# A change to a kernel

A Trainium2 kernel in Tile. Each change is traced through the code before it is run; then its result is given, and at the end why.

## The inputs

From the reference program:

~~~python
D_MODEL = 1024
BATCH = 1
SEQ = 256
DEPTH = 2
N_MIXERS = 2
SB_HEADS = 16
SB_HEAD_DIM = D_MODEL // SB_HEADS
Q_BLOCK = 128
D_RNN = (D_MODEL * 5) // 4
LRU_BLOCKS = 10
LRU_BLOCK_W = D_RNN // LRU_BLOCKS
CONV_W = 4
LRU_C = 8.0
D_FF = ((8 * D_MODEL // 3 + 127) // 128) * 128
N_SUB = 3
MACARON_W = 0.5
EPS = 1e-6
N_SB_LAYERS = (DEPTH + 1) // 2
N_LRU_LAYERS = DEPTH // 2
kernel_name = "hybrid_stickbreak_rglru_macaron_adaln"
_drawn_inputs = setup_inputs
def setup_inputs(seed: int = 0) -> dict:
    key = jax.random.key(seed)
    ks = jax.random.split(key, 24)
    D = D_MODEL
    f32 = jnp.float32
    nrm = lambda k, shape, s: jax.random.normal(k, shape, f32) * s
    x = nrm(ks[0], (BATCH, SEQ, D), 1.0)
    c = nrm(ks[1], (BATCH, D), 1.0)
    mod_w = nrm(ks[2], (DEPTH, D, N_SUB * 3 * D), 0.2 * D ** -0.5)
    mod_b = nrm(ks[3], (DEPTH, N_SUB * 3 * D), 0.05)
    norm_g = 1.0 + nrm(ks[4], (DEPTH, N_SUB, D), 0.02)
    ffn_w_gu = nrm(ks[5], (DEPTH, 2, D, 2 * D_FF), D ** -0.5)
    ffn_w_down = nrm(ks[6], (DEPTH, 2, D_FF, D), D_FF ** -0.5)
    sb_w_qkv = nrm(ks[7], (N_SB_LAYERS, D, 3 * D), D ** -0.5)
    sb_w_o = nrm(ks[8], (N_SB_LAYERS, D, D), D ** -0.5)
    lru_w_in = nrm(ks[9], (N_LRU_LAYERS, D, 2 * D_RNN), D ** -0.5)
    lru_conv_w = nrm(ks[10], (N_LRU_LAYERS, CONV_W, D_RNN), CONV_W ** -0.5)
    lru_conv_b = nrm(ks[11], (N_LRU_LAYERS, D_RNN), 0.02)
    lru_w_r = nrm(ks[12], (N_LRU_LAYERS, LRU_BLOCKS, LRU_BLOCK_W, LRU_BLOCK_W), LRU_BLOCK_W ** -0.5)
    lru_b_r = nrm(ks[13], (N_LRU_LAYERS, D_RNN), 0.1)
    lru_w_i = nrm(ks[14], (N_LRU_LAYERS, LRU_BLOCKS, LRU_BLOCK_W, LRU_BLOCK_W), LRU_BLOCK_W ** -0.5)
    lru_b_i = nrm(ks[15], (N_LRU_LAYERS, D_RNN), 0.1)
    a_c = jax.random.uniform(ks[16], (N_LRU_LAYERS, D_RNN), f32, 0.9, 0.999)
    a0 = a_c ** (1.0 / LRU_C)
    lru_lambda = jnp.log(a0) - jnp.log1p(-a0)
    lru_w_out = nrm(ks[17], (N_LRU_LAYERS, D_RNN, D), D_RNN ** -0.5)
    final_norm_g = 1.0 + nrm(ks[18], (D,), 0.02)
    return {"x": x, "c": c, "mod_w": mod_w, "mod_b": mod_b, "norm_g": norm_g,
            "ffn_w_gu": ffn_w_gu, "ffn_w_down": ffn_w_down,
            "sb_w_qkv": sb_w_qkv, "sb_w_o": sb_w_o,
            "lru_w_in": lru_w_in, "lru_conv_w": lru_conv_w, "lru_conv_b": lru_conv_b,
            "lru_w_r": lru_w_r, "lru_b_r": lru_b_r, "lru_w_i": lru_w_i, "lru_b_i": lru_b_i,
            "lru_lambda": lru_lambda, "lru_w_out": lru_w_out, "final_norm_g": final_norm_g}
def setup_inputs(seed=0):
    import zlib
    import numpy as np
    out = dict(_drawn_inputs(seed))
    spreads = {}
    factors = {'lru_b_r': 8.0, 'lru_b_i': 3.405, 'final_norm_g': 2.909}
    for name, (base, spread) in spreads.items():
        noise = np.random.default_rng([zlib.crc32(name.encode()), seed]).standard_normal(out[name].shape)
        drawn = base * np.exp(spread * noise) if base else spread * noise
        out[name] = __import__('jax').numpy.asarray(drawn.astype(out[name].dtype))
    for name, factor in factors.items():
        out[name] = (out[name] * factor).astype(out[name].dtype)
    return out
~~~

## The kernel

This version passes the check below. Parts that the changes do not touch are left out, as marked.

~~~python
from contextlib import ExitStack
import concourse.bass as bass
import concourse.tile as tile
from concourse import mybir
from concourse._compat import with_exitstack
F32 = mybir.dt.float32
F32R = mybir.dt.float32r
BF16 = mybir.dt.bfloat16
AF = mybir.ActivationFunctionType
ALU = mybir.AluOpType
PSUM = bass.MemoryType.PSUM
P = 128
T = 256
TX = T + 2
D = 1024
KD = D // P
DFF = 2816
NF = DFF // P
DR = 1280
NR = DR // P
NB = NR // 2
S = 384
EPS = 1e-6
NEG = -1e30
LRU_C = 8.0
MAC = 0.5
CH = 2048
HALF = 1024
SQ = 8
NFIRST = 2
LAT0, RATE0, RATE = 950.0, 390.0, 360.0
SMALL = (1, 7)
NA = 2
HXPAD, HKPAD, ARPAD = 112, 16, 176
KICKS = (2, 3, 7, 9, 11, 15, 19)
OFF_NG = 0
OFF_MB = OFF_NG + 6 * KD
OFF_FG = OFF_MB + 2 * 9 * KD
OFF_CW = OFF_FG + KD
OFF_CB = OFF_CW + 4 * NR
OFF_BR = OFF_CB + NR
OFF_BI = OFF_BR + NR
OFF_LAM = OFF_BI + NR
NPAR = OFF_LAM + NR
NP0 = OFF_MB + 3 * KD
TABLES = {
    "silu": "silu_and_others",
    "sqrt": "sqrt_and_others",
    "lnexp": "natural_log_exp_and_others",
    "sig": "sigmoid_and_others",
    "exp": "exp_and_others",
    "gelu": "gelu_apprx_tanh_and_others",
}
TABLE_NS = 1283.0
CELL = P
LOOK, MARGIN = 6, 500.0
class Space:
    def __init__(self, name, cells, view, prev=()):
        self.name, self.cells, self.view, self.prev = name, cells, view, prev
        self.queue, self.head, self.live = [], 0, 0
        self.exclusive = False
        self.last = 0.0
        self.free = [0.0] * cells
    def fit(self, n):
        best = None
        for a in range(self.cells - n + 1):
            part = self.free[a : a + n]
            if None in part:
                continue
            t = max(part)
            if best is None or t < best[0]:
                best = (t, a)
        return best
    def drained(self):
        return self.head == len(self.queue) and self.live == 0
class Buf:
    def __init__(self, space=None, n=1, ap=None, name=""):
        self.space, self.n, self.fixed, self.name = space, n, ap, name
        self.at, self.uses, self.hist, self.all, self.users = None, 0, {}, [], []
    def __call__(self):
        return self.fixed if self.fixed is not None else self.space.view(self.at, self.n)
class Op:
    __slots__ = ("eng", "cost", "fn", "deps", "succ", "left", "ready", "allocs", "bufs", "table", "prio", "nominal",
                 "start", "end", "seq", "soft", "lat")
LAT = {"PE": 230.0, "ACT": 210.0, "DVE": 170.0, "DMA": 3500.0, "POOL": 200.0}
START = {"PE": 1170.0, "DVE": 2840.0, "ACT": 1960.0, "DMA": 1750.0}
SAME = {"PE": 0.0, "ACT": 140.0, "DVE": 60.0, "DMA": 0.0, "POOL": 100.0}
class Program:
    def __init__(self):
        self.ops, self.loads = [], {}
        self.pe = 0.0
    def op(self, eng, cost, fn, r=(), w=(), after=(), table=None, lat=None):
        o = Op()
        o.eng, o.cost, o.fn, o.table, o.lat = eng, cost, fn, table, lat
        o.deps, o.succ, o.allocs, o.seq = {}, [], [], len(self.ops)
        o.nominal = self.pe if eng == "PE" else None
        if eng == "PE":
            self.pe += cost
            self.last_pe = o
        bufs = set()
        for acc, write in ((r, False), (w, True)):
            for b in acc:
                b, part = b if isinstance(b, tuple) else (b, None)
                bufs.add(b)
                if write and b.space is not None and not b.hist:
                    o.allocs.append(b)
                    b.space.queue.append(b)
                parts = list(b.hist) if part is None else [part, None]
                for q in parts:
                    h = b.hist.get(q)
                    if h is None:
                        continue
                    if h[0] is not None:
                        o.deps[h[0]] = True
                    if write:
                        for x in h[1]:
                            o.deps.setdefault(x, False)
                if write:
                    if part is None:
                        b.hist = {None: [o, []]}
                    else:
                        b.hist[part] = [o, []]
                else:
                    b.hist.setdefault(part, [None, []])[1].append(o)
        for x in after:
            o.deps.setdefault(x, False)
        o.deps.pop(o, None)
        for b in bufs:
            b.uses += 1
            b.users.append(o)
            if b.space is not None and b.space.exclusive:
                for x in b.all:
                    if x.eng != eng:
                        o.deps[x] = True
                b.all.append(o)
        o.bufs = bufs
        self.ops.append(o)
        return o
    @staticmethod
    def lag(a, b, data):
        if a.eng == b.eng:
            return SAME[a.eng] if data else 0.0
        return (a.lat or LAT[a.eng]) if data else 100.0
    def schedule(self):
        ops = self.ops
        for o in ops:
            for d, data in o.deps.items():
                d.succ.append((o, data))
        spaces = {b.space for o in ops for b in o.bufs if b.space is not None}
        for o in ops:
            o.soft = []
        for sp in spaces:
            alloc = {b: o for o in ops for b in o.allocs if b.space is sp}
            j, used = 0, 0
            for i, b in enumerate(sp.queue):
                if i:
                    alloc[sp.queue[i - 1]].soft.append((alloc[b], False))
                while j < len(sp.queue) and used + sp.queue[j].n <= sp.cells:
                    used += sp.queue[j].n
                    j += 1
                if j < len(sp.queue):
                    a = alloc[sp.queue[j]]
                    for u in b.users:
                        if u.seq < a.seq:
                            u.soft.append((a, True))
                used -= b.n
        for o in reversed(ops):
            p = o.nominal if o.nominal is not None else self.pe + 1e5
            for s, data in o.succ:
                p = min(p, s.prio - o.cost - self.lag(o, s, data))
            for s, held in o.soft:
                p = min(p, s.prio - (o.cost + 100.0 if held else 0.0))
            o.prio = p
        for o in ops:
            o.left, o.ready = len(o.deps), 0.0
        free = {e: START.get(e, 0.0) for e in LAT}
        cand = {e: [] for e in LAT}
        for o in ops:
            if not o.left:
                cand[o.eng].append(o)
        table = None
        order = []
        busy, gap, loads = 0.0, None, self.loads
        late = 0.0
        queue = {e: sorted((o for o in ops if o.eng == e), key=lambda o: (o.prio, o.seq)) for e in ("ACT", "DVE")}
        head = {e: 0 for e in queue}
        for o in ops:
            o.start = None
        def guess(o, depth):
            t = 0.0
            for d, data in o.deps.items():
                if d.start is not None:
                    t = max(t, d.end + self.lag(d, o, data))
                elif depth == 0:
                    return None
                else:
                    g = guess(d, depth - 1)
                    if g is None:
                        return None
                    t = max(t, max(g, free[d.eng]) + d.cost + self.lag(d, o, data))
            return t
        def wait_for(e, t, o):
            q = queue[e]
            while head[e] < len(q) and q[head[e]].start is not None:
                head[e] += 1
            n, i = 0, head[e]
            slack = o.prio + late - t
            while n < LOOK and i < len(q):
                u = q[i]
                i += 1
                if u.start is not None:
                    continue
                n += 1
                if u is o or u.prio >= o.prio:
                    break
                g = guess(u, 3)
                if g is None or g >= t + o.cost or g <= t:
                    continue
                if u.prio + late - g < o.cost and u.prio + late - g < slack - MARGIN:
                    return g
            return None
        def possible(o):
            t = o.ready
            for b in o.allocs:
                sp = b.space
                if sp.queue[sp.head] is not b:
                    return None
                for q in sp.prev:
                    if not q.drained():
                        return None
                    t = max(t, q.last)
                f = sp.fit(b.n)
                if f is None:
                    return None
                t = max(t, f[0])
            return t
        while len(order) < len(ops):
            best, again = None, False
            for e, c in cand.items():
                ok = []
                for o in c:
                    t = possible(o)
                    if t is not None:
                        ok.append((max(t, free[e]), o))
                if not ok:
                    continue
                t0 = min(t for t, _ in ok) + 60.0
                pick = None
                for t, o in ok:
                    if t > t0:
                        continue
                    p = o.prio
                    if o.table is not None and o.table != table:
                        p += 4000.0
                    if pick is None or (p, o.seq) < pick[:2]:
                        pick = (p, o.seq, t, o)
                if e in queue:
                    g = wait_for(e, pick[2], pick[3])
                    if g is not None:
                        fits = [(o.prio, o.seq, t, o) for t, o in ok
                                if t + o.cost <= g + 100.0 and (o.table is None or o.table == table)]
                        if fits:
                            pick = min(fits, key=lambda v: v[:2])
                        else:
                            free[e] = min(g, pick[2] + 150.0)
                            again = True
                            continue
                if best is None or (pick[2], pick[0]) < best[:2]:
                    best = (pick[2], pick[0], pick[3])
            if best is None and again:
                continue
            if best is None:
                raise RuntimeError("no operation can go on")
            t, _, o = best
            cand[o.eng].remove(o)
            if o.eng == "ACT":
                if t - busy >= TABLE_NS and (gap is None or t - busy > gap[0]):
                    gap = (t - busy, o)
                if o.table is not None:
                    if o.table != table:
                        if gap is None:
# ... lines 282 to 285 left out
                busy = t + o.cost
            o.start, o.end = t, t + o.cost
            free[o.eng] = o.end
            if o.eng == "PE":
                late = t - o.nominal
            for b in o.allocs:
                sp = b.space
                sp.head += 1
                sp.live += 1
                b.at = sp.fit(b.n)[1]
                for i in range(b.at, b.at + b.n):
                    sp.free[i] = None
            for b in o.bufs:
                b.uses -= 1
                if b.uses == 0 and b.space is not None:
                    sp = b.space
                    sp.live -= 1
                    t = o.end + 120.0 if b.hist else o.end
                    b.rel = max(getattr(b, "rel", 0.0), t)
                    for i in range(b.at, b.at + b.n):
                        sp.free[i] = b.rel
                    sp.last = max(sp.last, b.rel)
                else:
                    b.rel = max(getattr(b, "rel", 0.0), o.end + 120.0)
            for s, data in o.succ:
                s.left -= 1
                s.ready = max(s.ready, o.end + self.lag(o, s, data))
                if not s.left:
                    cand[s.eng].append(s)
            order.append(o)
        return sorted(order, key=lambda o: o.start)
def c_act(n, psum=False, ptr=0):
    return (51.0 if psum else 93.0) + 0.8333 * n + 93.0 * ptr
def c_dve(n):
    return 68.0 + 1.042 * n
def c_mm(n, passes=3):
    return (432.0 if passes == 4 else 114.0 * passes) * max(n, 256) / 256
def c_dma(n, rate=RATE):
    return n * P * 4 / rate + 20.0
@with_exitstack
def trunk(ctx, tc, xT, cb, par, modw, gu0, gu, wdn, qk, wv, wo, win, wri, wout, out):
    nc = tc.nc
    act, dve, pe, pool, sp = nc.scalar, nc.vector, nc.tensor, nc.gpsimd, nc.sync
    ctx.enter_context(tc.manual_schedule())
    pr = Program()
    const = ctx.enter_context(tc.tile_pool(name="const", bufs=1))
    psum = ctx.enter_context(tc.tile_pool(name="ps", bufs=1, space=PSUM))
    def f32(ap):
        return ap.bitcast(F32)
    def ring(name, n, cols, dt=F32, pl=const, pitch=0):
        if pitch:
            whole = pl.tile([P, n * pitch], dt, tag=name, name=name)
            tiles = [whole[:, i * pitch : i * pitch + cols] for i in range(n)]
        else:
            tiles = [pl.tile([P, cols], dt, tag=f"{name}{i}", name=f"{name}{i}") for i in range(n)]
        return Space(name, n, lambda at, _: tiles[at]), tiles
# ... lines 342 to 347 left out
    const.tile([P, HXPAD], F32, tag="pad0", name="pad0")
    hxr, _ = ring("hx", 20, TX, F32R, pitch=320)
    const.tile([P, HKPAD], F32, tag="pad2", name="pad2")
# ... lines 351 to 367 left out
        def view(which):
            def v(at, n):
                enter(k)
                return phase["tiles"][which][:, at * CELL : (at + n) * CELL]
            return v
# ... lines 373 to 376 left out
    def enter(k):
        if phase["now"] == k:
            return
        assert phase["now"] == k - 1
        if phase["stack"] is not None:
            phase["stack"].close()
        st = ExitStack()
        pl = st.enter_context(tc.tile_pool(name=f"ph{k}", bufs=1, reuse_waits="tile"))
        tiles = []
        for n, c, dt in zip("rf", phases[k]["size"], (F32R, F32)):
            tiles.append(pl.tile([P, c * CELL], dt, name=f"arena{n}{k}") if c else None)
        phase.update(tiles=tiles, stack=st, now=k)
    def fixed(name, cols, dt=F32):
        return const.tile([P, cols], dt, tag=name, name=name)
# ... lines 391 to 423 left out
    def col(off, n=1):
        return pars()[:, off : off + n]
# ... lines 426 to 430 left out
    fixed("pad1", ARPAD)
    def dma(dst, src, n, w, after=(), lat=None, rate=RATE):
        return pr.op("DMA", c_dma(n, rate), lambda: sp.dma_start(dst(), src), w=w, after=after, lat=lat)
    def act_dma(dst, src, r, w, lat=2600.0):
        return pr.op("ACT", 60.0, lambda: act.dma_start(dst(), src), r, w, lat=lat)
    def A(o, i, f, n, r, w, table=None, psum=False, ptr=0, after=(), **kw):
        def fn():
            act.activation(o(), i(), f, **{k: (v() if callable(v) else v) for k, v in kw.items()})
        return pr.op("ACT", c_act(n, psum, ptr), fn, r, w, after, table)
    def V(fn, n, r, w, cost=None, ptr=0):
        return pr.op("DVE", cost or c_dve(n) + 62.0 * ptr, fn, r, w)
    def load(src, n, name, chain=None, size=HALF):
        raw = Buf(rawr, name=f"raw_{name}")
# ... lines 444 to 447 left out
        for a in range(0, n, size):
# ... lines 449 to 453 left out
            def fh(h=h, a=a, m=m):
                act.activation(h()[:, :m], raw()[:, a : a + m], AF.Copy)
            def fl(h=h, lo=lo, a=a, m=m):
                dve.tensor_tensor(lo()[:, :m], raw()[:, a : a + m], f32(h()[:, :m]), ALU.subtract)
            pr.op("ACT", c_act(m), fh, [(raw, part)], [h])
            V(fl, m, [(raw, part), h], [lo])
            res.append((h, lo))
        return res
    class Acc:
        def __init__(self, name):
            self.b = Buf(banks, name=name)
            self.started = False
        def group(self, part, o, w, wc, xs, xc, stop, parts=(None,), passes=(0, 1, 2)):
# ... lines 467 to 470 left out
            xh, xl = xs
            def fn():
                seq = ((wh, xh), (wh, xl), (wl, xh))
                for n, i in enumerate(passes):
                    u, v = seq[i]
                    pe.matmul(o(b()), wc(u()), xc(v()), start=start and n == 0, stop=stop and n == len(passes) - 1,
                              skip_group_check=True)
# ... lines 478 to 481 left out
            wr = [(b, part)] + ([(b, "start")] if start else [])
            return pr.op("PE", c_mm(n, len(passes)), fn, rd, wr)
    xs_n = [T]
    def group32(acc, part, o, w, wc, x32, xc, n, stop):
        b = acc.b
        start = not acc.started
        acc.started = True
        wb = w[0] if isinstance(w, tuple) else w
        pr.op("PE", c_mm(n, 4), lambda: pe.matmul(o(b()), wc(wb()), xc(x32()), start=start, stop=stop, skip_group_check=True),
              [w, x32] + ([] if start else [(b, "start")]), [(b, part)] + ([(b, "start")] if start else []))
    def group(acc, part, o, w, wc, xs, xc, n, stop, parts=(None,)):
        xs_n[0] = n
        return acc.group(part, o, w, wc, xs, xc, stop, parts)
    def mod_tile(l, s, w, t, after=(), lat=None, rate=RATE, raw=None):
        m = mraw[l, s, w]
        raw = raw or Buf(modr)
        load_ = dma(raw, modw[l, (s * 3 + w) * KD + t], D, [raw], after, lat, rate)
        def fn():
            dve.scalar_tensor_tensor(raw(), raw(), 1.0, cact(), ALU.mult, ALU.mult, accum_out=m()[:, t : t + 1])
        V(fn, D, [raw, cact], [raw, (m, t)])
        return load_
    def mod_final(l, s, w, t0=0, n=KD):
# ... lines 504 to 521 left out
    def add_square(gen, d):
        if d == 0:
            q = ssq[gen] = Buf(ssqr)
            A(q, x[d], AF.Square, T, [x[d]], [q])
            return
        q = Buf(sqr)
        A(q, x[d], AF.Square, T, [x[d]], [q])
        a = ssq[gen]
        if gen == "end" and d >= KD - 2:
            ssq[gen] = (a if isinstance(a, tuple) else (a,)) + (q,)
        else:
            V(lambda: dve.tensor_tensor(a(), a(), q(), ALU.add), T, [q, a], [a])
    def rstd(gen):
        qs = ssq.pop(gen)
        qs = qs if isinstance(qs, tuple) else (qs,)
        b = Buf(banks)
        for i, q in enumerate(qs):
            pr.op("PE", c_mm(T, 4), lambda i=i, q=q: pe.matmul(b()[:, :T], ones, q(), start=i == 0, stop=i == len(qs) - 1),
                  [q] + [b] * (i > 0), [b])
        r = Buf(rmsr)
        o = Buf(rstr)
        A(r, lambda: b()[:, :T], AF.Ln, T, [b], [r], table="lnexp", psum=True, ptr=1, bias=eps_t, scale=1.0 / D)
        A(o, r, AF.Exp, T, [r], [o], table="lnexp", scale=-0.5)
        return o
    def scaled(gen, d):
        gs, sh = mfin[gen + (1,)], mfin[gen + (0,)]
        hi, lo = Buf(hxr), Buf(hxr)
        gcur.setdefault(gen, []).append((hi, lo))
        c = slice(d, d + 1)
        shc = lambda: sh()[:, c].to_broadcast([P, 2])
        A(lambda: hi()[:, T:], shc, AF.Copy, 2, [(sh, d)], [(hi, 1)])
        V(lambda: dve.tensor_tensor(lo()[:, T:], shc(), f32(hi()[:, T:]), ALU.subtract), 2, [(sh, d), (hi, 1)], [(lo, 1)])
        A(lambda: hi()[:, :T], x[d], AF.Copy, T, [x[d], (gs, d)], [(hi, 0)], ptr=1, scale=lambda: gs()[:, c])
        V(lambda: dve.scalar_tensor_tensor(lo()[:, :T], x[d](), gs()[:, c], f32(hi()[:, :T]), ALU.mult, ALU.subtract), T,
          [x[d], (gs, d), (hi, 0)], [(lo, 0)], ptr=1)
    def norm_chunk(gen, d, q, plain=None):
        gs, sh = mfin[gen + (1,)], mfin[gen + (0,)]
        hp, hi, lo = Buf(hpr), Buf(hxr), Buf(hxr)
        hcur.setdefault(gen, []).append((hi, lo))
        c = slice(d, d + 1)
        V(lambda: dve.scalar_tensor_tensor(hp(), x[d](), gs()[:, c], q(), ALU.mult, ALU.mult), T, [x[d], (gs, d), q], [hp], ptr=1)
        if plain is not None:
            A(plain, hp, AF.Identity, T, [hp, (sh, d)], [plain], ptr=1, bias=lambda: sh()[:, c])
        A(lambda: hi()[:, :T], hp, AF.Identity, T, [hp, (sh, d)], [hi], ptr=1, bias=lambda: sh()[:, c])
        V(lambda: dve.scalar_tensor_tensor(lo()[:, :T], hp(), sh()[:, c], f32(hi()[:, :T]), ALU.add, ALU.subtract), T,
          [hp, (sh, d), hi], [lo], ptr=1)
    def norm(gen, q):
        for d in range(KD):
            norm_chunk(gen, d, q)
        other_copy(gen)
    def other_copy(gen, k=0):
        hi, lo = hcur[gen][k]
        h2, l2 = hkick[gen] = Buf(hkr), Buf(hkr)
        A(h2, lambda: f32(hi()[:, :T]), AF.Copy, T, [hi], [h2])
        V(lambda: dve.tensor_copy(l2(), f32(lo()[:, :T])), T, [lo], [l2])
# ... lines 577 to 582 left out
        def step(d, k):
            acc, j = place[d]
            y, yc = ys(k)
            o = lambda b: b[:, j * T : (j + 1) * T]
            if k < 2 * n32:
                c0 = (k % 2) * D + d * P
                group32(acc, j, o, ws[k], lambda u: u[:, c0 : c0 + P], y, lambda v: v[:, yc], T, False)
            else:
                group(acc, j, o, ws[k], lambda u: u[:, d * P : (d + 1) * P], y, lambda v: v[:, yc], T, k == 2 * n - 1)
        def residual(d):
            finish(gate, nxt, d, *place[d])
# ... lines 594 to 616 left out
    def finish(gate, nxt, d, acc, j):
        def fn():
            dve.scalar_tensor_tensor(x[d](), acc.b()[:, j * T : (j + 1) * T], gate()[:, d : d + 1], x[d](), ALU.mult,
                                     ALU.add)
        V(fn, T, [(acc.b, j), (gate, d), x[d]], [x[d]], ptr=1)
        add_square(nxt, d)
        if nxt != "end":
            scaled(nxt, d)
        else:
            A(x[d], x[d], AF.Copy, T, [x[d], pars], [x[d]], ptr=1, scale=lambda: col(OFF_FG + d))
# ... lines 627 to 640 left out
    def up(acc, ws, gen, kick=False, k0=0):
        first = NA if gen == (0, 0) else 0
        ks = [first] + [k for k in range(k0, KD) if k != first]
        for n, k in enumerate(ks):
            for g in range(2):
                i, c0 = (k - k0) // 4, (k - k0) % 4 * 256 + g * P
                h = hkick[gen] if kick and n == 0 else hcur[gen][k]
                group(acc, (g, 0), lambda b, g=g: b[:, g * T : (g + 1) * T], ws[i],
                      lambda u, c0=c0: u[:, c0 : c0 + P], h, lambda v: v[:, :T], T, n == len(ks) - 1)
    def kick_op(acc, j):
        b = acc.b
        pr.op("PE", 130.0, lambda: pe.matmul(b()[:, j * T : j * T + 64], zero, ident[:, :64], start=False, stop=False,
                                             skip_group_check=True), [(b, "start")], [(b, j)])
    def up_first(gen, ws, scale=(1.0, 1.0)):
# ... lines 655 to 665 left out
        def evict(i, g):
            b, t, c = accs[i][g].b, Buf(tr), Buf(bcr)
            V(lambda: dve.tensor_scalar(c()[:, :1], b()[:, T : T + 1], scale[g], None, ALU.mult), 1, [b], [c])
            V(lambda: dve.scalar_tensor_tensor(t(), b()[:, :T], scale[g], q(), ALU.mult, ALU.mult), T, [b, q], [t])
            return t, c, lambda: c()[:, :1]
# ... lines 671 to 673 left out
    def swiglu_tile(acc, y, old=None):
        b = acc.b
        sg, a = Buf(sgr), Buf(ar)
        if old is None:
            A(sg, lambda: b()[:, :T], AF.Silu, T, [(b, (0, 0))], [sg], table="silu", psum=True)
            V(lambda: dve.tensor_tensor(a(), b()[:, T:], sg(), ALU.mult), T, [(b, (1, 0)), sg], [a])
        else:
            p = old
            V(lambda: dve.tensor_tensor(p(), b(), p(), ALU.add), 2 * T, [(b, (0, 0)), (b, (1, 0)), old], [old])
            A(sg, lambda: p()[:, :T], AF.Silu, T, [old], [sg], table="silu")
            V(lambda: dve.tensor_tensor(a(), p()[:, T:], sg(), ALU.mult), T, [old, sg], [a])
        split(y, a, T)
    def split(y, a, n):
        A(y[0], a, AF.Copy, n, [a], [y[0]])
        V(lambda: dve.tensor_tensor(y[1](), a(), f32(y[0]()), ALU.subtract), n, [a, y[0]], [y[1]])
    def ffn(l, s, nxt, hook):
        j = 2 * l + (s == 2)
        R, F = new_phase(2 * NF * 2, 4 * SQ if j == 0 else 0)
        ys = []
        def tile_out():
            ys.append((Buf(R, 2), Buf(R, 2)))
            return ys[-1]
        if j == 0:
# ... lines 697 to 703 left out
            def early(k, w):
                if k == KD:
                    return
                last[:] = [mod_tile(0, 0, w, k, last, LAT0, RATE0, Buf(F, 8) if k < 2 else None)]
                m, f = mraw[0, 0, w], mfin[0, 0, w]
                mc, fc = lambda: m()[:, k : k + 1], lambda: f()[:, k : k + 1]
                if w == 0:
                    A(fc, mc, AF.Identity, 1, [(m, k), (pars, 0)], [(f, k)], ptr=1, bias=lambda: col(OFF_MB + k))
                else:
                    A(fc, mc, AF.Identity, 1, [(m, k), (pars, 0), base], [(f, k)], ptr=2, bias=lambda: base()[:, k : k + 1],
                      scale=lambda: col(OFF_NG + k))
# ... lines 715 to 731 left out
            def tiles(accs, k, ws, size, stop):
                for f in range(SQ):
                    for g in range(2):
                        i, c0 = divmod((f * 2 + g) * P, size)
                        group(accs[f], (g, 0), lambda b, g=g: b[:, g * T : (g + 1) * T], ws[i],
                              lambda u, c0=c0: u[:, c0 : c0 + P], hcur[0, 0][k], lambda v: v[:, :T], T, stop)
            def weights(src, k, rows):
                size = HALF // 2 if k in SMALL else HALF
                done = [0]
                def chain(dst, s, n, w):
                    chained(dst, s, n, w)
                    done[0] += n
                    if rows and done[0] % HALF == 0:
                        early(k + 1, 2 - done[0] // HALF)
                return load(src, CH, f"gu0_{k}", chain, size), size
# ... lines 747 to 775 left out
            def first_out(g, gr, gc, u, ur, uc):
                sg, a = Buf(sgr), Buf(ar)
                A(sg, g, AF.Silu, T, [g, gr], [sg], table="silu", ptr=1, bias=gc)
                V(lambda: dve.scalar_tensor_tensor(a(), u(), uc(), sg(), ALU.add, ALU.mult), T, [u, ur, sg], [a], ptr=1)
                split(tile_out(), a, T)
# ... lines 781 to 792 left out
    def attention(l, s, nxt, hook):
        R, F = new_phase(88, 24)
        A(lam, lambda: col(OFF_LAM, NR), AF.Abs, NR, [pars], [lam], after=[pr.last_pe])
        A(lam, lam, AF.Exp, NR, [lam], [lam], table="lnexp", scale=-1.0)
        A(lam, lam, AF.Ln, NR, [lam], [lam], table="lnexp", bias=1.0)
# ... lines 798 to 802 left out
        def v_load(fp):
            vs[fp] = (Acc(f"v{fp}"), load(wv[fp], CH, f"v{fp}"))
        def v_mm(fp, tb):
            acc, w = vs[fp]
            for k in range(KD):
# ... lines 808 to 812 left out
                acc.started = True
                def fn(start=start, k=k, hh=hh, hl=hl, wh=wh, wl=wl, c0=c0, b=b):
                    o = b()[:, tb * T : (tb + 1) * T]
                    for n, (u, v) in enumerate(((hh, wh), (hh, wl), (hl, wh))):
                        pe.matmul(o, u()[:, tb * P : (tb + 1) * P], v()[:, c0 : c0 + 256], start=start and n == 0,
                                  stop=k == KD - 1 and n == 2, skip_group_check=True)
                pr.op("PE", c_mm(T), fn, [wh, wl, hh, hl] + ([] if start else [(b, "start")]),
                      [(b, tb)] + ([(b, "start")] if start else []))
        def v_out(fp):
            acc, _ = vs[fp]
            b = acc.b
            y = Buf(R, 4, name=f"vh{fp}"), Buf(R, 4, name=f"vl{fp}")
            rd = [(b, 0), (b, 1)]
            A(y[0], b, AF.Copy, 512, rd, [y[0]], psum=True)
            V(lambda: dve.tensor_tensor(y[1](), b(), f32(y[0]()), ALU.subtract), 512, rd + [y[0]], [y[1]])
            vs[fp] = y
        def q_load(f):
            return load(qk[f], CH, f"qk{f}")
# ... lines 831 to 835 left out
                def put(g, t, rd, c):
                    cols = slice(g * T, (g + 1) * T)
                    A(lambda: y[0]()[:, cols], t, AF.Identity, T, [t, rd], [(y[0], g)], ptr=1, bias=c)
                    V(lambda: dve.scalar_tensor_tensor(y[1]()[:, cols], t(), c(), f32(y[0]()[:, cols]), ALU.add,
                                                       ALU.subtract), T, [t, rd, (y[0], g)], [(y[1], g)])
# ... lines 841 to 845 left out
            def put2(g, scale):
                b, rd = acc.b, (acc.b, (g, 0))
                cols = slice(g * T, (g + 1) * T)
                A(lambda: y[0]()[:, cols], lambda: b()[:, cols], AF.Copy, T, [rd], [(y[0], g)], psum=True, scale=scale)
                V(lambda: dve.scalar_tensor_tensor(y[1]()[:, cols], b()[:, cols], scale, f32(y[0]()[:, cols]), ALU.mult,
                                                   ALU.subtract), T, [rd, (y[0], g)], [(y[1], g)])
# ... lines 852 to 854 left out
        BL = (slice(0, T), slice(T, S))
        def blk(ap, i):
            return ap.rearrange("p (e s) -> p e s", e=2)[:, :, BL[i]]
        def hd(ap, e):
            return ap[:, e * S : (e + 1) * S]
        def scores(f):
# ... lines 861 to 863 left out
            def masked(e):
                b = zs[f][e]
                def fn():
                    diag = b().rearrange("p (e t) -> p e t", e=2)[:, :, :P]
                    pe.matmul(diag, ident, mask.rearrange("p (e t) -> p e t", e=2), start=True, stop=False,
                              skip_group_check=True)
                pr.op("PE", c_mm(T, 1), fn, [], [b])
            zb = zs[f]
            def products():
                for i, (kc, qc) in enumerate(((slice(T, T + P), slice(0, T)), (slice(T + P, 2 * T), slice(P, T)))):
                    for n, (v, w) in enumerate(((qh, qh), (qh, ql), (ql, qh))):
                        for e in range(2):
                            rows = slice(e * 64, (e + 1) * 64)
                            pe.matmul(zb[e]()[:, BL[i]], v()[rows, kc], w()[rows, qc], start=False,
                                      stop=i == 1 and n == 2, skip_group_check=True)
            for e in range(2):
                masked(e)
            pr.op("PE", 730.0, products, [qh, ql], list(zb))
            for e in range(2):
                A(lambda e=e: hd(u(), e), lambda b=zs[f][e]: b()[:, :S], AF.Abs, S, [zs[f][e]], [(u, e)], psum=True)
# ... lines 884 to 890 left out
        def sums(f):
            sp_ = ws_.pop(f)
            w = Buf(F, 6, name=f"w{f}")
            def head(e):
                b = zs[f][e]
                def fn():
                    for q in sp_:
                        pe.matmul(b()[:, :S], ntri, hd(q(), e), start=False, stop=False, skip_group_check=True)
                    for j, q in enumerate(sp_):
                        pe.matmul(b()[:, P:T], none_, hd(q(), e)[:, T:], start=False, stop=j == 1, skip_group_check=True)
                pr.op("PE", c_mm(S, 2) + c_mm(P, 2), fn, list(sp_), [b])
                A(lambda: hd(w(), e), lambda: b()[:, :S], AF.Exp, S, [b], [(w, e)], table="lnexp", psum=True)
            for e in range(2):
                head(e)
            zs.pop(f)
            y = os_[f] = Buf(R, 6, name=f"wh{f}"), Buf(R, 6, name=f"wl{f}")
            split(y, w, W2)
        def values(f):
            wh, wl = os_.pop(f)
            vh, vl = vs[f // 2]
            b = Buf(banks)
            def fn():
                for tb in range(2):
                    vc = slice(tb * T + (f % 2) * P, tb * T + (f % 2 + 1) * P)
                    o = b() if tb == 0 else b().rearrange("p (e t) -> p e t", e=2)[:, :, P:]
                    for i, (u, v) in enumerate(((vh, wh), (vh, wl), (vl, wh))):
                        pe.matmul(o, u()[:, vc], blk(v(), tb), start=tb == 0 and i == 0, stop=i == 2,
                                  skip_group_check=True)
            pr.op("PE", c_mm(512) + c_mm(T), fn, [vh, vl, wh, wl], [b])
            oh, ol = os_[f] = Buf(R, 2, name=f"oh{f}"), Buf(R, 2, name=f"ol{f}")
            for e in range(2):
                rows = slice(e * 64, (e + 1) * 64)
                bi = lambda e=e, rows=rows: b()[rows, e * T : (e + 1) * T]
                A(lambda rows=rows: oh()[rows, :], bi, AF.Copy, T, [b], [(oh, e)], psum=True)
                V(lambda rows=rows, bi=bi: dve.tensor_tensor(ol()[rows, :], bi(), f32(oh()[rows, :]), ALU.subtract), T,
                  [b, (oh, e)], [(ol, e)])
        def v_proj(fp):
            v_load(fp)
            for tb in range(2):
                v_mm(fp, tb)
            v_out(fp)
        for f in range(8):
            hook(f)
            q_proj(f)
            if f >= 2:
                values(f - 2)
            if f in (0, 1, 3, 5):
                v_proj((f + 1) // 2)
            if f >= 1:
                sums(f - 1)
            scores(f)
        def tail(c):
            if c == 0:
                values(6)
                sums(7)
            if c == 1:
                values(7)
        down(l, s, nxt, [wo[:, 2 * c : 2 * c + 2, :].rearrange("p k d -> p (k d)") for c in range(4)],
             lambda k: (os_[k], slice(0, T)), 2, lambda c: hook(8 + c), tail, kicks=(1,))
    def rglru(l, s, nxt):
        N32 = 1
        R, F = new_phase(8 * (NB - N32), 86)
        xc, rr, th, gt, sig, wg, firsts = {}, {}, {}, {}, [], {}, []
        def of(t, n):
            return t[n // 2], n % 2, slice((n % 2) * T, (n % 2 + 1) * T)
        def conv(n, evict):
            xb = Buf(xbr)
            evict(n % 2, xb)
            if n % 2 == 0:
                xc[n // 2] = Buf(F, 4)
            c, e, cs = of(xc, n)
            V(lambda: dve.tensor_scalar(c()[:, cs], xb()[:, 1 : 1 + T], col(OFF_CW + n), col(OFF_CB + n), ALU.mult,
                                        ALU.add), T, [xb, pars], [(c, e)], ptr=2)
            for tap in range(1, 4):
                V(lambda tap=tap: dve.scalar_tensor_tensor(c()[:, cs], xb()[:, 1 + tap : 1 + tap + T],
                                                           col(OFF_CW + tap * NR + n), c()[:, cs], ALU.mult, ALU.add), T,
                  [xb, pars, (c, e)], [(c, e)], ptr=1)
        def gates(n):
            acc = Acc(f"ri{n}")
            if n % 4 == 0:
                m = min(4, NR - n)
                w = wg[n // 4] = Buf(modr)
                dma(lambda: w()[:, : m * 256], wri[:, n : n + m].rearrange("p n c -> p (n c)"), m * 256, [w])
            w = wg[n // 4]
            c, e, cs = of(xc, n)
            if e == 0:
                rr[n // 2], th[n // 2] = Buf(F, 4), Buf(F, 4)
            r, t = rr[n // 2], th[n // 2]
            for g in range(2):
                c0 = (n % 4) * 256 + g * P
                b, start = acc.b, g == 0
                pr.op("PE", c_mm(T, 4), lambda g=g, c0=c0, start=start: pe.matmul(
                    b()[:, g * T : (g + 1) * T], w()[:, c0 : c0 + P], c()[:, cs], start=start, stop=True,
                    skip_group_check=True), [w, (c, e)] + ([] if start else [(b, "start")]),
                    [(b, g)] + ([(b, "start")] if start else []))
            i = Buf(sgr)
            sig.append(A(lambda: r()[:, cs], lambda: b()[:, :T], AF.Sigmoid, T, [(b, 0), pars], [(r, e)], table="sig",
                         psum=True, ptr=1, bias=lambda: col(OFF_BR + n)))
            sig.append(A(i, lambda: b()[:, T:], AF.Sigmoid, T, [(b, 1), pars], [i], table="sig", psum=True, ptr=1,
                         bias=lambda: col(OFF_BI + n)))
            sig.append(A(lambda: t()[:, cs], lambda: r()[:, cs], AF.Tanh, T, [(r, e), psp], [(t, e)], table="sig", ptr=1,
                         scale=lambda: psp()[:, n : n + 1]))
            V(lambda: dve.tensor_tensor(c()[:, cs], c()[:, cs], i(), ALU.mult), T, [(c, e), i], [(c, e)])
        def xb_proj(n2):
            if n2 == 0:
                firsts.append(up_first((l, s), [load(win[1, i], CH, f"xb{i}") for i in range(NFIRST)]))
            if n2 < NFIRST:
                ts = next(firsts[0])
                def evict(e, xb):
                    t, rd, c = ts[e]
                    A(lambda: xb()[:, 4:], t, AF.Identity, T, [t, rd], [xb], ptr=1, bias=c)
            else:
                acc = Acc(f"xb{n2}")
                up(acc, load(win[1, n2], CH, f"xb{n2}"), (l, s), True)
                def evict(e, xb):
                    A(lambda: xb()[:, 4:], lambda: acc.b()[:, e * T : (e + 1) * T], AF.Copy, T, [(acc.b, (e, 0))], [xb],
                      psum=True)
            for e in range(2):
                conv(2 * n2 + e, evict)
        def gate_proj(n2):
            acc = Acc(f"gt{n2}")
            up(acc, load(win[0, n2], CH, f"gt{n2}"), (l, s), True)
            b = acc.b
            g = gt[n2] = Buf(F, 4)
            A(g, b, AF.Copy, 2 * T, [(b, (0, 0)), (b, (1, 0))], [g], psum=True)
        for n2 in range(NB):
            xb_proj(n2)
            if n2 >= 2:
                gates(2 * n2 - 4)
                gates(2 * n2 - 3)
        gate_proj(0)
        for n in range(6, NR):
            gates(n)
        exps, sqs, ys = [], [], []
        def decay(n2):
            r, t, q = rr[n2], th[n2], Buf(F, 4)
            for e in range(2):
                n, cs = 2 * n2 + e, slice(e * T, (e + 1) * T)
                exps.append(A(lambda cs=cs: r()[:, cs], lambda cs=cs: r()[:, cs], AF.Exp, T, [(r, e), nsp], [(r, e)],
                              table="exp", ptr=1, scale=lambda n=n: nsp()[:, n : n + 1], after=sig))
            A(q, r, AF.Square, 2 * T, [(r, 0), (r, 1)], [q])
            tt = [(t, 0), (t, 1)]
            V(lambda: dve.scalar_tensor_tensor(t(), q(), 1.0, t(), ALU.add, ALU.mult), 2 * T, [q] + tt, tt)
        def scan(n2):
            r, t, c = rr[n2], th[n2], xc[n2]
            tt, cc = [(t, 0), (t, 1)], [(c, 0), (c, 1)]
            sqs.append(A(t, t, AF.Sqrt, 2 * T, tt, tt, table="sqrt", after=exps))
            V(lambda: dve.tensor_tensor(c(), c(), t(), ALU.mult), 2 * T, cc + tt, cc)
            for e in range(2):
                cs = slice(e * T, (e + 1) * T)
                V(lambda cs=cs: dve.tensor_tensor_scan(t()[:, cs], r()[:, cs], c()[:, cs], 0.0, ALU.mult, ALU.add), T,
                  [(c, e), (r, e)], [(t, e)])
        def output(n2):
            g, t = gt[n2], th[n2]
            A(g, g, AF.Gelu_apprx_tanh, 2 * T, [g], [g], table="gelu", after=sqs)
            tt = [(t, 0), (t, 1)]
            V(lambda: dve.tensor_tensor(t(), t(), g(), ALU.mult), 2 * T, tt + [g], tt)
            if n2 < N32:
                y = t
            else:
                y = Buf(R, 4), Buf(R, 4)
                A(y[0], t, AF.Copy, 2 * T, tt, [y[0]])
                V(lambda: dve.tensor_tensor(y[1](), t(), f32(y[0]()), ALU.subtract), 2 * T, tt + [y[0]], [y[1]])
            for e in range(2):
                ys.append((y, slice(e * T, (e + 1) * T)))
        for n2 in range(NB):
            decay(n2)
        for n2 in range(NB):
            scan(n2)
        for n2 in range(1, NB):
            gate_proj(n2)
        for n2 in range(NB):
            output(n2)
        down(l, s, nxt, [wout[:, 2 * c : 2 * c + 2, :].rearrange("p k d -> p (k d)") for c in range(NB)],
             lambda k: ys[k], 2, n32=N32, kicks=(N32,))
    def final():
        q = rstd("end")
        def put(d0, n, eng, queue):
            o = xall[:, d0 * T : (d0 + n) * T].rearrange("p (d t) -> p d t", d=n)
            xs = x[d0 : d0 + n]
            def scale():
                (dve if eng == "DVE" else pool).tensor_tensor(o, o, q().unsqueeze(1).to_broadcast([P, n, T]), ALU.mult)
            pr.op(eng, c_dve(n * T) if eng == "DVE" else 150.0 + 2.2 * n * T, scale, xs + [q], xs)
            if queue == "SP":
                pr.op("DMA", c_dma(n * T), lambda: sp.dma_start(out[:, d0 : d0 + n, :], o), xs, [])
            else:
                act_dma(lambda: out[:, d0 : d0 + n, :], o, xs, [])
        for d0, n, eng, queue in ((0, 1, "DVE", "SP"), (2, 2, "POOL", "ACT"), (1, 1, "DVE", "ACT"), (4, 1, "DVE", "SP"),
                                  (5, 1, "DVE", "ACT"), (6, 1, "DVE", "SP"), (7, 1, "DVE", "ACT")):
            put(d0, n, eng, queue)
    last = []
    def chained(dst, src, n, w):
        last[:] = [dma(dst, src, n, w, last, LAT0, RATE0)]
    def busy(n):
        b = Buf(banks)
        for _ in range(n):
            pr.op("PE", 430.0, lambda: [pe.matmul(b()[:, :T], zero, mask, start=True, stop=True) for _ in range(2)], [], [b], [pr.last_pe])
    def first_loads():
        c, b = Buf(modr), [Buf(banks), Buf(banks)]
        act_dma(lambda: pars()[:, :NP0], par[:, :NP0], [], [(pars, 0)])
        last[:] = [pr.op("DMA", 450.0, lambda: sp.dma_start(c()[:1, :], cb), [], [c], last, lat=LAT0 - 440.0)]
        for h in range(2):
            cs = slice(h * 512, (h + 1) * 512)
            pr.op("PE", 4 * 427.0, lambda h=h, cs=cs: pe.matmul(b[h]()[:, :], ones[:1, :], c()[:1, cs], start=True, stop=True),
                  [c], [b[h]])
            A(lambda cs=cs: cact()[:, cs], b[h], AF.Silu, 512, [b[h]], [(cact, h)], table="silu", psum=True)
        def square(d, q, eng):
            if eng == "ACT":
                A(q, x[d], AF.Square, T, [x[d]], [q])
            else:
                V(lambda: dve.tensor_tensor(q(), x[d](), x[d](), ALU.mult), T, [x[d]], [q])
        def add(a, b):
            V(lambda: dve.tensor_tensor(a(), a(), b(), ALU.add), T, [a, b], [a])
        total = []
        for d in range(0, KD, 4):
            o = xall[:, d * T : (d + 4) * T].rearrange("p (d t) -> p d t", d=4)
            chained(lambda o=o: o, xT[:, d : d + 4, :], 4 * T, x[d : d + 4])
            t, q, u, v = Buf(ssqr), Buf(hpr), Buf(sqr), Buf(sqr)
            for i, (z, eng) in enumerate(((t, "DVE"), (q, "ACT"), (u, "ACT"), (v, "DVE" if d else "ACT"))):
                square(d + i, z, eng)
                if i:
                    add(t, z)
            total.append(t)
        ssq[0, 0] = tuple(total)
    first_loads()
    parts = [(0, 0, 2), (0, 1, 1), (0, 1, 0), (0, 1, 2), (0, 2, 1), (0, 2, 0), (0, 2, 2)]
    parts += [(1, i, w) for i in range(3) for w in (1, 0, 2)]
    steps = [parts[:3], parts[3:4], parts[4:5], parts[5:6], parts[6:9], parts[9:12]] + [[p] for p in parts[12:]]
    todo = [(key, t) for step in steps for t0 in (range(0, KD, 4) if len(step) > 1 else (0,)) for key in step
            for t in range(t0, t0 + (4 if len(step) > 1 else KD))]
    rate = {0: (1.0, SQ, 42), 1: (1.5, 0, 9), 2: (1.3, 0, 32), 3: (1.3, 0, 32)}
    due = {0: 24, 1: 48, 2: 72, 3: len(todo)}
    def hook(ph):
        r, lo, hi = rate[ph]
        done = [0.0]
        def fn(pos):
            if pos < lo:
                return
            done[0] += r * (pos - done[1] if len(done) > 1 else 1)
            done[1:] = [pos]
            while todo and (done[0] >= 1.0 or (pos >= hi and len(parts) * KD - len(todo) < due[ph])):
                done[0] -= 1.0
                key, t = todo.pop(0)
                mod_tile(*key, t, after=[pr.last_pe])
                if t % 4 == 3:
                    mod_final(*key, t - 3, 4)
        return fn
    ffn(0, 0, (0, 1), hook(0))
    attention(0, 1, (0, 2), hook(1))
    ffn(0, 2, (1, 0), hook(2))
    ffn(1, 0, (1, 1), hook(3))
    rglru(1, 1, (1, 2))
    assert not todo
    ffn(1, 2, "end", lambda f: None)
    final()
    order = pr.schedule()
    import sys
    [print("PLAN", o.eng, round(o.start), round(o.end), o.seq, file=sys.stderr) for o in order]
    for o in order:
        for t in pr.loads.get(o, []):
            act.preload_act_table_set(TABLES[t])
        o.fn()
    phase["stack"].close()
def _layout(i):
    import numpy as np
    def cols(v):
        return np.asarray(v).reshape(-1, P).T
    c = np.ascontiguousarray
    a = {}
    a["xT"] = c(i["x"].reshape(T, KD, P).transpose(2, 1, 0))
    a["cb"] = c(i["c"].reshape(1, D))
    a["par"] = c(np.concatenate(
        [cols(i[n]) for n in ("norm_g", "mod_b", "final_norm_g", "lru_conv_w", "lru_conv_b", "lru_b_r", "lru_b_i",
                              "lru_lambda")], axis=1))
    a["modw"] = c(i["mod_w"].transpose(0, 2, 1)).reshape(2, 9 * KD, P, D)
    gu = i["ffn_w_gu"].reshape(4, KD, P, 2, NF, P)
    first = gu[0].transpose(0, 1, 3, 2, 4)
    a["gu0"] = np.concatenate([first[:, :, :SQ], first[:NA, :, SQ : 2 * SQ]]).reshape(KD + NA, P, SQ * 2 * P)
    a["gu"] = c(gu.transpose(0, 4, 2, 1, 3, 5)).reshape(4, NF, P, CH)
    a["wdn"] = c(i["ffn_w_down"].reshape(4, NF, P, KD, P).transpose(0, 2, 3, 1, 4)).reshape(4, P, NF * D)
    w = i["sb_w_qkv"].reshape(KD, P, 3, 8, P)
    a["qk"] = c(w[:, :, :2].transpose(3, 1, 0, 2, 4)).reshape(8, P, CH)
    a["wv"] = c(w[:, :, 2].reshape(KD, P, 4, 2 * P).transpose(2, 1, 0, 3)).reshape(4, P, CH)
    a["wo"] = c(i["sb_w_o"].reshape(KD, P, D).transpose(1, 0, 2))
    w = i["lru_w_in"].reshape(KD, P, 2, NR // 2, 2 * P)
    a["win"] = c(w.transpose(2, 3, 1, 0, 4)).reshape(2, NR // 2, P, CH)
    w = np.stack([i["lru_w_r"].reshape(NR, P, P), i["lru_w_i"].reshape(NR, P, P)], axis=1)
    a["wri"] = c(w.transpose(2, 0, 1, 3)).reshape(P, NR, 2 * P)
    a["wout"] = c(i["lru_w_out"].reshape(NR, P, D).transpose(1, 0, 2))
    return a
_INS = ["xT", "cb", "par", "modw", "gu0", "gu", "wdn", "qk", "wv", "wo", "win", "wri", "wout"]
def kernel(**inputs):
    import numpy as np
    import concourse.bacc as bacc
    from concourse.bass_utils import run_bass_kernel_spmd
    laid = _layout({k: np.asarray(v) for k, v in inputs.items()})
    nc = bacc.Bacc("TRN2", target_bir_lowering=False, num_devices=1, dynamic_dma_scratch_size=2048)
    arrays, args = {}, []
    for name in _INS:
        a = laid[name]
        arrays[f"in_{name}"] = a
        args.append(nc.dram_tensor(f"in_{name}", a.shape, mybir.dt.from_np(a.dtype), kind="ExternalInput").ap())
    args.append(nc.dram_tensor("out_0", (P, KD, T), F32, kind="ExternalOutput").ap())
    with tile.TileContext(nc) as tc:
        trunk(tc, *args)
    r = run_bass_kernel_spmd(nc, [arrays], core_ids=[0])
    o = r.results[0]["out_0"]
    return np.ascontiguousarray(o.transpose(2, 1, 0)).reshape(1, T, D)
~~~

## The check

Each version is built for the chip and then run in the instruction-level simulator with its race detector on. The run must end, and the outputs must be finite and agree with the reference within bounds. A version can fail by a data race, a semaphore race, a deadlock, NaN or inf, wrong values, a read of memory that it has not written, or a refusal by the build. The simulator fills memory that was never written with NaN and refuses most reads of bytes that still belong to an earlier tile. Tile gives a tile its slot at its first write; tiles of one tag take their slots in the order in which the code first writes them, while other ready work may be reordered; a deadlock over slots is found when the kernel is built.

## Change 1, to the kernel above

~~~diff
--- before.py
+++ after.py
@@ -83,7 +83,7 @@
     __slots__ = ("eng", "cost", "fn", "deps", "succ", "left", "ready", "allocs", "bufs", "table", "prio", "nominal",
                  "start", "end", "seq", "soft", "lat")
 LAT = {"PE": 230.0, "ACT": 210.0, "DVE": 170.0, "DMA": 3500.0, "POOL": 200.0}
-START = {"PE": 1170.0, "DVE": 2840.0, "ACT": 1960.0, "DMA": 1750.0}
+START = {"PE": 1170.0, "DVE": 2840.0, "ACT": 1960.0, "DMA": 2800.0}
 SAME = {"PE": 0.0, "ACT": 140.0, "DVE": 60.0, "DMA": 0.0, "POOL": 100.0}
 class Program:
     def __init__(self):
@@ -1088,7 +1088,7 @@
     def first_loads():
         c, b = Buf(modr), [Buf(banks), Buf(banks)]
         act_dma(lambda: pars()[:, :NP0], par[:, :NP0], [], [(pars, 0)])
-        last[:] = [pr.op("DMA", 450.0, lambda: sp.dma_start(c()[:1, :], cb), [], [c], last, lat=LAT0 - 440.0)]
+        last[:] = [pr.op("DMA", 450.0, lambda: sp.dma_start(c()[:1, :], cb), [], [c], last, lat=LAT0 - 1490.0)]
         for h in range(2):
             cs = slice(h * 512, (h + 1) * 512)
             pr.op("PE", 4 * 427.0, lambda h=h, cs=cs: pe.matmul(b[h]()[:, :], ones[:1, :], c()[:1, cs], start=True, stop=True),
~~~

### Trace

1. The diff, hunk by hunk.
   - Hunk 1: `START["DMA"]` goes from 1750.0 to 2800.0. `schedule` reads it in `free = {e: START.get(e, 0.0) for e in LAT}`. It touches no buffer, bank, tag or shape.
   - Hunk 2: the `lat` of the `cb` load goes from `LAT0 - 440.0` = 510.0 to `LAT0 - 1490.0` = -540.0. It touches the planning lag from that load to its readers of `c`, the two PE ops. The DMA's operands and its `w=[c]` stay.

2. What does the new latency evaluate to in `lag`? The line is `return (a.lat or LAT[a.eng]) if data else 100.0`. -540.0 is truthy, so the fallback 3500.0 is not taken, and the lag is -540.0. Before: start 1750, end 2200, ready 2710. After: start 2800, end 3250, ready 3250 - 540 = 2710. The planned readiness of the `ones` matmul is the same 2710.

3. Can a negative lag put a reader before its producer in emission order? The return is `sorted(order, key=lambda o: o.start)`. The load starts at 2800. The first PE reader has ready 2710, and PE is free from 1170 unless other PE work sits ahead. `possible` gives t = 2710, so `max(t, free[e])` is 2710 when PE is idle. Its `start` is then 2710, below 2800. The sort places the matmul before the `dma_start` that fills `c`.

4. Does another PE op hold the reader past 2800? `busy(n)` is defined, but no printed call appears before `first_loads()`. A call may sit in the omitted `ffn` lines, yet those ops come later in trace order. If `busy` is called there, its ops carry `after` `pr.last_pe`, a dependency on an earlier PE op. Such ops therefore cannot fill PE before the first matmul. Other PE ops with no dependency at time 0 would be `masked` in attention, which reads nothing; its bank allocation must be at the head of `banks.queue`, and `first_loads` queues its two banks first. So PE is free at 1170, and the first matmul starts at 2710.

5. Does the scheduler's loop itself still admit the order? The load is chosen first, since the matmul's `left` becomes 0 only after it. Its `cand` insertion happens at that moment, with `s.ready = max(0, 2710)`. The loop continues normally, and only the final sort by `start` swaps the two. Before the change, 2710 was above the load's 1750, so the sort kept them in order.

6. Could the load start earlier than 2800, or the matmul be delayed by its bank? For DMA `free` is 2800, and `last` is empty when `first_loads` begins, so start is exactly 2800. The allocs of `c` (space `modr`) and of `b[0]` (space `banks`) are first in their queues, with `free` 0.0 cells, unless some omitted setup op allocates earlier. The ones matmul does not list `ones` as a read, so no constant setup delays it in the plan. Nothing printed adds delay.

7. What follows on emission? The loop `for o in order: ... o.fn()` calls the matmul's `pe.matmul(b[h]()[:, :], ones[:1, :], c()[:1, cs], ...)` first. `b.at` is already set by `schedule`, so `c()` resolves to the ring's tile 0. Tile traces instructions in the order in which they are called, so no write to this `modr` tile precedes the read. The tile has no slot by a first write, and its bytes were never written. The later `dma_start` becomes a write after that read, so no wait protects the matmul.

8. Is the second matmul also affected? The first costs 1708, so h = 1 starts at 4418, after 2800. Only h = 0 is misplaced. One is enough: columns 0 to 511 of `c` are read unwritten. `cact()` would take NaN through Silu if the read were allowed.

9. Do other ops cross the same way? The `xT` loads have lat LAT0 = 950, positive. `act_dma` uses 2600 or the value given. The `cb` load is the only negative lag printed. The later `chained` loads shift by 1050 ns in the plan, which changes order among independent ops only; Tile draws the waits from the traced order.

10. How is it met first? The read comes before any write of that tile, which is a read of unwritten memory. A builder refusal of a read of a tile without a slot is conceivable, and NaN downstream is a later effect. The Trainium skill does not say which check speaks first. The read itself is the fault and is certain on the planned times. The forecast is a read of never-written memory at the h = 0 `ones` matmul.

Verdict before the run: it reads memory that it has not written, or goes out of bounds (chance of passing: 7 in 100).

### Result

The version read memory that it had not written, or went out of bounds.

~~~text
RuntimeError: Attempt to read data for sbuf tensor rawm0_74 (id: 9) accessed memory that's uninitialized
~~~

## Trying a fix

Steps 3 and 7 found this fault. `rawm0_74` is likely the `modr` tile behind `c`, read by the h = 0 matmul. With the sort by `start` left in place, a repair must keep every reader's planned start from preceding its producer's; bounding `s.ready` covers any negative `lat` and keeps both changed lines.

~~~diff
--- before.py
+++ after.py
@@ -310,5 +310,5 @@
             for s, data in o.succ:
                 s.left -= 1
-                s.ready = max(s.ready, o.end + self.lag(o, s, data))
+                s.ready = max(s.ready, o.start, o.end + self.lag(o, s, data))
                 if not s.left:
                     cand[s.eng].append(s)
~~~

The matmul's readiness becomes max(2800, 2710) = 2800. At equal starts the stable sort keeps the order of `order`, where the load was appended first, so the write is emitted before the read. Edges with a nonnegative lag are unchanged. The later DMA plan may reorder other work, but only along recorded dependencies and space queues; a slot or phase fault hidden by the first one is a small remaining risk. Chance of passing: 91 in 100.

The patched version passed the check.

The run confirms that the order now holds in the simulator; the patched version was not run on a chip. The patch cures the fault and keeps both hunks, giving up 90 ns of the planned compensation: readiness is 2800, not 2710. `guess` still adds the unbounded lag, but it only estimates times for ACT and DVE picks. That the tile is `modr` rests on left-out lines; the try only calls it likely.

## Why change 1 failed

The rule comes from the code: emission follows planned start, so a producer's cost plus lag below zero can put a reader ahead of it. Before the change, 450 + 510 = 960 kept the reader behind its load; after it, 450 - 540 = -90 does not.

A chip would be harmed too (not run). Tile derives waits from the traced accesses, so the later load waits on the matmul, never the reverse. The matmul would use leftover SBUF bytes, and `cact` columns 0 to 511 would be wrong.

The trace in hindsight. The forecast was right. Steps 2, 3 and 7 decided it, and they hold. Step 8's 2710 + 1708 = 4418 leaves only h = 0 ahead of the load. Step 4's view of `busy` and step 6's absence of setup work rested partly on left-out lines. The result fits both, though the crossing needs only PE idle and a bank free at some point in the 90 ns before the load, wherever the load starts. Step 10's doubt about which check speaks first is settled: the uninitialized read was reported. The patched version passed with the -540 lag still in place, which bears out that the planned order was the fault.

To carry over. When a change edits cost or latency constants in a kernel that sorts its own operations by planned start, check that each producer's cost plus lag does not go below zero, because a negative sum can emit the reader before the write and leave it without a wait.
